# A change to a kernel

A Trainium2 kernel in raw Bass. Each change is traced through the code before it is run; then its result is given, and at the end why.

## The inputs

From the reference program:

~~~python
D_MODEL = 1024
BATCH = 1
SEQ = 256
DEPTH = 4
N_MIXERS = 3
BLK = 128
D_FF = 2816
PLE_DIM = 256
LN_EPS = 1e-5
ROPE_THETA = 10000.0
DEEPNORM_ALPHA = (2 * DEPTH) ** 0.25
DEEPNORM_BETA = (8 * DEPTH) ** -0.25
SB_HEADS = 16
SB_HEAD_DIM = 64
SWA_Q_HEADS = 16
SWA_KV_HEADS = 2
SWA_HEAD_DIM = 64
SWA_WINDOW = 128
DIL_HEADS = 16
DIL_HEAD_DIM = 64
DIL_GROUPS = ((128, 1), (512, 4), (2048, 16))
N_SB = (DEPTH + 2) // 3
N_SWA = (DEPTH + 1) // 3
N_DIL = DEPTH // 3
NEG_INF = -1e30
kernel_name = 'hybrid_interleaved_sb_swa_dilated_macaron'
_drawn_inputs = setup_inputs
def setup_inputs(seed: int = 0) -> dict:
    key = jax.random.key(seed)
    ks = jax.random.split(key, 18)
    f32 = jnp.float32
    def nrm(k, shape, scale):
        return jax.random.normal(k, shape, f32) * scale
    sb_w = SB_HEADS * SB_HEAD_DIM
    swa_in = (SWA_Q_HEADS + 2 * SWA_KV_HEADS) * SWA_HEAD_DIM
    swa_w = SWA_Q_HEADS * SWA_HEAD_DIM
    dil_in = len(DIL_GROUPS) * 3 * DIL_HEADS * DIL_HEAD_DIM
    dil_w = DIL_HEADS * DIL_HEAD_DIM
    return {
        'x': nrm(ks[0], (BATCH, SEQ, D_MODEL), 1.0),
        'p': nrm(ks[1], (DEPTH, BATCH, SEQ, PLE_DIM), 1.0),
        'ffn1_w_in': nrm(ks[2], (DEPTH, D_MODEL, 2 * D_FF), D_MODEL ** -0.5),
        'ffn1_w_out': nrm(ks[3], (DEPTH, D_FF, D_MODEL), D_FF ** -0.5 * DEEPNORM_BETA),
        'ffn2_w_in': nrm(ks[4], (DEPTH, D_MODEL, 2 * D_FF), D_MODEL ** -0.5),
        'ffn2_w_out': nrm(ks[5], (DEPTH, D_FF, D_MODEL), D_FF ** -0.5 * DEEPNORM_BETA),
        'ln_g': 1.0 + nrm(ks[6], (DEPTH, 3, D_MODEL), 0.02),
        'ln_b': nrm(ks[7], (DEPTH, 3, D_MODEL), 0.02),
        'sb_w_in': nrm(ks[8], (N_SB, D_MODEL, 3 * sb_w), D_MODEL ** -0.5),
        'sb_w_out': nrm(ks[9], (N_SB, sb_w, D_MODEL), sb_w ** -0.5 * DEEPNORM_BETA),
        'swa_w_in': nrm(ks[10], (N_SWA, D_MODEL, swa_in), D_MODEL ** -0.5),
        'swa_sinks': nrm(ks[11], (N_SWA, SWA_Q_HEADS), 0.5),
        'swa_w_out': nrm(ks[12], (N_SWA, swa_w, D_MODEL), swa_w ** -0.5 * DEEPNORM_BETA),
        'dil_w_in': nrm(ks[13], (N_DIL, D_MODEL, dil_in), D_MODEL ** -0.5),
        'dil_w_out': nrm(ks[14], (N_DIL, dil_w, D_MODEL), dil_w ** -0.5 * DEEPNORM_BETA),
        'ple_w_proj': nrm(ks[15], (DEPTH, PLE_DIM, D_MODEL), PLE_DIM ** -0.5),
        'ple_w_gate': nrm(ks[16], (DEPTH, D_MODEL, D_MODEL), D_MODEL ** -0.5),
    }
def setup_inputs(seed=0):
    import zlib
    import numpy as np
    out = dict(_drawn_inputs(seed))
    spreads = {}
    factors = {'swa_sinks': 24.833}
    for name, (base, spread) in spreads.items():
        noise = np.random.default_rng([zlib.crc32(name.encode()), seed]).standard_normal(out[name].shape)
        drawn = base * np.exp(spread * noise) if base else spread * noise
        out[name] = __import__('jax').numpy.asarray(drawn.astype(out[name].dtype))
    for name, factor in factors.items():
        out[name] = (out[name] * factor).astype(out[name].dtype)
    return out
~~~

## The kernel

This version passes the check below. Parts that the changes do not touch are left out, as marked.

~~~python
from contextlib import ExitStack
import concourse.bass as bass
from concourse import mybir
F32 = mybir.dt.float32
F32R = mybir.dt.float32r
I32 = mybir.dt.int32
ALU = mybir.AluOpType
ACT = mybir.ActivationFunctionType
P = 128
D = 1024
S = 256
NT = S // P
DEPTH = 4
FF = 2816
PLE = 256
HD = 64
HALF = 8
PAIRS = HALF // 2
ALPHA = (2 * DEPTH) ** 0.25
EPS = 1e-5
NEG = -1e30
RING = 6
LEAD = 4
UW = 1024
BLK = 512
NJ = FF // BLK
DIL = ((128, 1), (512, 4), (2048, 16))
NG = len(DIL)
CONST = {}
# ... lines 30 to 33 left out
    CONST[_name] = (_at, _at + _n)
    _at += _n
CONST_W = _at
def mixer_of(l):
    return ("sb", "swa", "dil")[l % 3]
class Signal:
    def __init__(self, sem):
        self.sem, self.place = sem, {}
    def note(self, *key):
        self.place[key] = len(self.place) + 1
    def at(self, *key):
        return self.place[key]
def triples_of(l):
    kind = mixer_of(l)
    if kind == "swa":
        return [("q", 0, 0), ("kv", 0, 0), ("attn", 0, 0), ("q", 1, 0), ("attn", 1, 0)]
    steps = []
    for hh in range(2):
        for g in range(NG if kind == "dil" else 1):
            steps += [("q", hh, g), ("k", hh, g), ("v", hh, g)]
        steps.append(("attn", hh, 0))
    return steps
def units_of(step):
    return 2 if step == "kv" else 4
def build_program(nc, A, out):
    ctx = ExitStack()
    with ctx:
        def sb(name, shape, dt=F32):
            return ctx.enter_context(nc.sbuf_tensor(name, shape, dt))
        raw = sb("raw", [P, RING, UW])
        wh = sb("wh", [P, RING, UW], F32R)
        wl = sb("wl", [P, RING, UW], F32R)
# ... lines 66 to 73 left out
        gb = sb("gb", [P, 2, D])
        consts = sb("consts", [P, CONST_W])
        ident_r = sb("ident_r", [P, P], F32R)
        kill_r = sb("kill_r", [P, 2, P], F32R)
        rsum = sb("rsum", [P, NT, 2])
        nmean = sb("nmean", [P, NT, 1])
# ... lines 80 to 84 left out
        nsink = sb("nsink", [P, 16])
# ... lines 86 to 101 left out
        eg = arena[:, 0:NT * D].rearrange("p (t n) -> p t n", t=NT)
        xn = arena[:, 0:NT * D].rearrange("p (t n) -> p t n", t=NT)
# ... lines 104 to 110 left out
        ps = ctx.enter_context(nc.psum_tensor("ps", [P, 8, BLK], F32))
# ... lines 112 to 119 left out
        def const(name):
            a, b = CONST[name]
            return consts[:, a:b]
        ident = const("ident")
        def signal(name):
            return Signal(ctx.enter_context(nc.semaphore(name)))
        def semaphore(name):
            return ctx.enter_context(nc.semaphore(name))
        landed = [semaphore(f"landed{s}") for s in range(RING)]
        hi_done = semaphore("hi_done")
        lo_done = semaphore("lo_done")
        w_used = semaphore("w_used")
        x_landed = semaphore("x_landed")
        c_landed = semaphore("c_landed")
        g_landed = semaphore("g_landed")
        b_landed = semaphore("b_landed")
        p_landed = semaphore("p_landed")
        stored = [semaphore(f"stored{t}") for t in range(NT)]
        acc_ready = signal("acc_ready")
        t_ready = signal("t_ready")
        th_done = signal("th_done")
        tl_done = signal("tl_done")
        silu_done = signal("silu_done")
        h_done = signal("h_done")
        x_new = signal("x_new")
        mean_done = signal("mean_done")
        ssq_done = signal("ssq_done")
        rstd_done = signal("rstd_done")
        tok_done = signal("tok_done")
        v_done = signal("v_done")
# ... lines 150 to 158 left out
        sig_done = signal("sig_done")
        own_act = semaphore("own_act")
        own_dve = semaphore("own_dve")
        mh_done = semaphore("mh_done")
        masks_done = semaphore("masks_done")
# ... lines 164 to 170 left out
        UNITS = u
        NST = len(stages)
        ends = {}
        def note_stream(key, i):
            for t in range(NT):
                for c in range(2):
                    t_ready.note(key, i, t, c), th_done.note(key, i, t, c), tl_done.note(key, i, t, c)
        note_stream("x", 0)
        for kind, l, i, u0, n in stages:
# ... lines 180 to 212 left out
                    th_done.note("o", i, c), tl_done.note("o", i, c)
            else:
                ends["gate", i] = u0 + 8
                t_ready.note("p", i), th_done.note("p", i), tl_done.note("p", i), sig_done.note(i)
            ends["y", i] = u0 + n
            acc_ready.note("y", i, 0), acc_ready.note("y", i, 1)
            for t in range(NT):
                x_new.note(i, t, 0), x_new.note(i, t, 1)
                if kind != "ple":
                    mean_done.note(i, t), ssq_done.note(i, t), rstd_done.note(i, t)
            if i + 1 < NST:
                note_stream("x", i + 1)
        norm_index = {i: 3 * l + ("ffn1", "mix", "ffn2").index(kind) for kind, l, i, _, _ in stages if kind != "ple"}
        def wait(eng, sig, *key):
            eng.wait_ge(sig.sem, sig.at(*key))
        def view(ring, slot, ncol):
            return ring[:, slot, :].rearrange("p (k n) -> p k n", n=ncol)
        block = ctx.enter_context(nc.Block())
        @block.sync
        def _(sp):
            st = {"u": 0}
            def load(src, rows, cols, ncol, base=None):
                u = st["u"]
                st["u"] += 1
                if u >= RING:
                    sp.wait_ge(lo_done, u - RING + 1 + (0 if base is None else base))
                nk = UW // ncol
                v = src.rearrange("(k p) n -> p k n", p=P)
                sp.dma_start(view(raw, u % RING, ncol),
                             v[:, bass.ds(rows, nk), bass.ds(cols, ncol)]).then_inc(landed[u % RING], 16)
            def ffn(l, i, win, wout):
                def block_of(j, base, first=False):
                    for k in range(0, 8, 2):
                        load(win, k, j * BLK, BLK, base)
                    if not first:
                        for k in range(2):
                            for c in range(2):
                                load(wout, j * 4 - 4 + 2 * k, c * BLK, BLK, base)
                    for k in range(0, 8, 2):
                        load(win, k, j * BLK + FF, BLK, base)
                block_of(0, None, True)
                norm_load(i)
                with sp.Fori(0, NJ - 1) as r:
                    block_of(r + 1, r * 12)
                st["u"] += 12 * (NJ - 2)
                for c in (NJ * BLK, NJ * BLK + FF):
                    for k in (0, 4):
                        load(win, k, c, 256)
                down = [(NJ * 4 - 4 + 2 * k, c) for k in range(3) for c in range(2)]
                for k, c in down[0:2] + sorted(down[2:6], key=lambda kc: kc[1]):
                    load(wout, k, c * BLK, BLK)
            def norm_load(i):
                n = norm_index[i]
                if n:
                    before = i - 1 if i - 1 in norm_index else i - 2
                    wait(sp, x_new, before, 1, 1)
                sp.dma_start(gb[:, 0, :], A["ln_g"].rearrange("l k n -> (l k) n")[n].partition_broadcast(P)).then_inc(g_landed, 16)
                sp.dma_start(gb[:, 1, :], A["ln_b"].rearrange("l k n -> (l k) n")[n].partition_broadcast(P)).then_inc(b_landed, 16)
            sp.dma_start(x[:], A["x"][0].rearrange("(t p) n -> p t n", p=P)).then_inc(x_landed, 16)
            sp.dma_start(consts[:, 0:CONST["sink"][0]], A["consts"]).then_inc(c_landed, 16)
            sp.dma_start(const("sink"), A["swa_sinks"][0].partition_broadcast(P)).then_inc(p_landed, 16)
            for kind, l, i, u0, n in stages:
                assert st["u"] == u0, (kind, st["u"], u0)
                if kind == "ffn1":
# ... lines 277 to 307 left out
            for t in range(NT):
                sp.wait_ge(stored[t], 16)
        @block.gpsimd
        def _(pool):
            pool.memset(mhalf[:], -0.5).then_inc(mh_done, 1)
            pool.wait_ge(mh_done, 1)
            for kind, l, i, u0, n in stages:
                if kind != "ple":
                    for t in range(NT):
                        wait(pool, ssq_done, i, t)
                        pool.tensor_scalar(veps[:, t, :], ssq[:, t, :], 1.0 / D, EPS, ALU.mult, ALU.add).then_inc(mh_done, 1)
                        pool.wait_ge(mh_done, 2 + 2 * norm_index[i] + t)
                        pool.tensor_tensor(rstd[:, t, :], veps[:, t, :], mhalf[:], ALU.pow).then_inc(rstd_done.sem, 1)
        @block.scalar
        def _(act):
            st = {"u": 0, "own": 0}
            def own(ins):
                st["own"] += 1
                ins.then_inc(own_act, 1)
                act.wait_ge(own_act, st["own"])
            def split(n=1, loop=None):
                for _ in range(n):
                    u = st["u"]
                    if u >= UNITS:
                        return
                    st["u"] += 1
                    du, dr = loop or (0, 0)
                    act.wait_ge(landed[u % RING], 16 * (u // RING + 1) + dr)
                    if u >= RING:
                        act.wait_ge(w_used, u - RING + 1 + du)
                    act.activation(wh[:, u % RING, :], raw[:, u % RING, :], ACT.Copy).then_inc(hi_done, 1)
            def stream_t(key, i, t):
                for c in range(2):
                    wait(act, t_ready, key, i, t, c)
                    act.activation(xh[:, 4 * c:4 * c + 4, t, :], ps[:, 2 * t + c, :].rearrange("p (k m) -> p k m", m=P),
                                   ACT.Copy).then_inc(th_done.sem, 1)
            def hidden_t(i, j, n, at, dj=0):
                act.wait_ge(t_ready.sem, t_ready.at("h", i, j) + dj)
                for t in range(NT):
                    ins = act.activation(hth[:, at:at + n, t, :], ps[:, 2 + t, 0:n * P].rearrange("p (c m) -> p c m", m=P), ACT.Copy)
                ins.then_inc(th_done.sem, 1)
# ... lines 349 to 353 left out
            def ffn(i):
                split(8 - 4)
                silu(i, 0, BLK)
                split(4)
                with act.Fori(0, NJ - 1) as r:
                    lp = (r * 12, r * 32)
                    split(3, lp)
                    hidden_t(i, 0, 4, 0, r)
                    split(2, lp)
                    silu(i, 1, BLK, r)
                    split(7, lp)
                st["u"] += 12 * (NJ - 2)
                split(2)
                hidden_t(i, NJ - 1, 4, 0)
                silu(i, NJ, 256)
                split(4)
                hidden_t(i, NJ, 2, 4)
            def boundary(kind, i):
                for t in range(NT):
                    if kind != "ple":
                        wait(act, mean_done, i, t)
                        act.activation(sq, x[:, t, :], ACT.Square, bias=nmean[:, t, :], accum_out=ssq[:, t, :]).then_inc(ssq_done.sem, 1)
                    if i + 1 < NST:
                        if t == 0:
                            split(2)
                        stream_t("x", i + 1, t)
            def copy_t(what, i, hh, g, dst):
                wait(act, t_ready, what, i, hh, g)
                n = 2 if what == "kv" else 4
                for t in range(NT):
                    ins = act.activation(dst[:, g, 0:n, t * P:(t + 1) * P],
                                         ps[:, 4 + t, 0:n * P].rearrange("p (c m) -> p c m", m=P), ACT.Copy)
                ins.then_inc(th_done.sem, 1)
            def softmax_half(kind, i, hh):
                ng = NG if kind == "dil" else 1
# ... lines 389 to 433 left out
            def mix(l, i):
                kind = mixer_of(l)
                u_out = ends["y", i] - 8
                late = []
                for n, (what, hh, g) in enumerate(triples_of(l)):
                    if what == "attn":
                        for f in late:
                            f()
                        late = []
                        if hh == 1:
                            act.wait_ge(w_used, u_out)
                            act.activation(xh[:, 0:4], o, ACT.Copy).then_inc(th_done.sem, 1)
                        stick_half(i, hh) if kind == "sb" else softmax_half(kind, i, hh)
                        wait(act, acc_ready, "o", i, hh)
                        if hh == 0:
                            act.activation(o, oall, ACT.Copy).then_inc(o_done.sem, 1)
                        else:
                            act.activation(xh[:, 4:8], oall, ACT.Copy).then_inc(th_done.sem, 1)
                        continue
                    nu = units_of(what)
                    if kind == "sb" and (what, hh) == ("q", 1):
                        late = [lambda what=what, hh=hh, g=g: copy_t(what, i, hh, g, qT)]
                        continue
                    split(nu - 1)
                    for f in late:
                        f()
                    late = []
                    split(1)
                    if what != "v":
                        late = [lambda what=what, hh=hh, g=g: copy_t(what, i, hh, g, qT if what == "q" else kT)]
                split(4)
            def ple(i):
                split(2)
                wait(act, t_ready, "p", i)
                act.activation(pth[:], ps[:, 0, :].rearrange("p (c t m) -> p c t m", c=2, t=NT), ACT.Copy).then_inc(th_done.sem, 1)
                split(4)
                act.wait_ge(w_used, ends["gate", i])
                for t in range(NT):
                    ins = act.activation(eg[:, t, :], ps[:, 4 + 2 * t:6 + 2 * t, :].rearrange("p c n -> p (c n)"), ACT.Sigmoid)
                ins.then_inc(sig_done.sem, 1)
            split(LEAD)
            for t in range(NT):
                stream_t("x", 0, t)
            act.activation(ident_r[:], ident, ACT.Copy).then_inc(masks_done, 1)
            act.activation(kill_r[:], const("kill").rearrange("p (b q) -> p b q", b=2), ACT.Copy).then_inc(masks_done, 1)
            for kind, l, i, u0, n in stages:
                assert st["u"] == u0 + LEAD, (kind, st["u"], u0)
                if kind in ("ffn1", "ffn2"):
                    ffn(i)
                elif kind == "mix":
                    mix(l, i)
                else:
                    ple(i)
                split(2)
                boundary(kind, i)
        @block.vector
        def _(dve):
            st = {"u": 0, "own": 0}
            def own(ins):
                st["own"] += 1
                ins.then_inc(own_dve, 1)
                dve.wait_ge(own_dve, st["own"])
            def split(n=1, du=0):
                for _ in range(n):
                    u = st["u"]
                    if u >= UNITS:
                        return
                    st["u"] += 1
                    dve.wait_ge(hi_done, u + 1 + du)
                    dve.tensor_tensor(wl[:, u % RING, :], raw[:, u % RING, :], wh[:, u % RING, :].bitcast(F32),
                                      ALU.subtract).then_inc(lo_done, 1)
            def stream_t(key, i, t):
                for c in range(2):
                    wait(dve, th_done, key, i, t, c)
                    dve.tensor_tensor(xl[:, 4 * c:4 * c + 4, t, :], ps[:, 2 * t + c, :].rearrange("p (k m) -> p k m", m=P),
                                      xh[:, 4 * c:4 * c + 4, t, :].bitcast(F32), ALU.subtract).then_inc(tl_done.sem, 1)
            def hidden_t(i, j, n, at, dj=0):
                dve.wait_ge(th_done.sem, th_done.at("h", i, j) + dj)
                for t in range(NT):
                    ins = dve.tensor_tensor(htl[:, at:at + n, t, :], ps[:, 2 + t, 0:n * P].rearrange("p (c m) -> p c m", m=P),
                                            hth[:, at:at + n, t, :].bitcast(F32), ALU.subtract)
                ins.then_inc(tl_done.sem, 1)
# ... lines 516 to 521 left out
            def ffn(i):
                split(8)
                hidden(i, 0, BLK)
                with dve.Fori(0, NJ - 1) as r:
                    split(3, r * 12)
                    hidden_t(i, 0, 4, 0, r)
                    split(9, r * 12)
                    hidden(i, 1, BLK, r)
                st["u"] += 12 * (NJ - 2)
                split(2)
                hidden_t(i, NJ - 1, 4, 0)
                split(2)
                hidden(i, NJ, 256)
                split(2)
                hidden_t(i, NJ, 2, 4)
            def y_wait(kind, i, t, c):
                if t == 0:
                    wait(dve, acc_ready, "y", i, c)
                else:
                    dve.wait_ge(w_used, ends["y", i] - (0 if c else 1 if kind == "ple" else 2))
            def residual(kind, i, t, c):
                y_wait(kind, i, t, c)
                h = slice(c * BLK, (c + 1) * BLK)
                return dve.scalar_tensor_tensor(x[:, t, h], x[:, t, h], ALPHA, ps[:, 4 + 2 * t + c, :], ALU.mult, ALU.add,
                                                accum_out=rsum[:, t, c:c + 1])
            def center(i, t, ins):
                own(ins)
                dve.tensor_scalar(nmean[:, t, :], rsum[:, t, 0:1], rsum[:, t, 1:2], -1.0 / D, ALU.add, ALU.mult).then_inc(mean_done.sem, 1)
                wait(dve, mean_done, i, t)
                if t == 0:
                    dve.wait_ge(g_landed, 16 * (norm_index[i] + 1))
                    dve.wait_ge(b_landed, 16 * (norm_index[i] + 1))
                return dve.scalar_tensor_tensor(xn[:, t, :], x[:, t, :], nmean[:, t, :], gb[:, 0, :], ALU.add, ALU.mult)
            def scale(i, t):
                wait(dve, rstd_done, i, t)
                for c in range(2):
                    h = slice(c * BLK, (c + 1) * BLK)
                    dve.scalar_tensor_tensor(x[:, t, h], xn[:, t, h], rstd[:, t, :], gb[:, 1, h], ALU.mult,
                                             ALU.add).then_inc(x_new.sem, 1)
            def embed(i, t):
                for c in range(2):
                    if t == 0 and c == 0:
                        wait(dve, sig_done, i)
                    y_wait("ple", i, t, c)
                    h = slice(c * BLK, (c + 1) * BLK)
                    own(dve.tensor_tensor(eg[:, t, h], eg[:, t, h], ps[:, 2 * t + c, :], ALU.mult))
                    dve.tensor_tensor(x[:, t, h], x[:, t, h], eg[:, t, h], ALU.add).then_inc(x_new.sem, 1)
            def boundary(kind, i):
                more = i + 1 < NST
                if kind == "ple":
                    for t in range(NT):
                        embed(i, t)
                        if t == 0:
                            split(2)
                        if more:
                            stream_t("x", i + 1, t)
                    return
                residual(kind, i, 0, 0)
                own(center(i, 0, residual(kind, i, 0, 1)))
                split(1)
                scale(i, 0)
                split(1)
                stream_t("x", i + 1, 0)
                residual(kind, i, 1, 0)
                own(center(i, 1, residual(kind, i, 1, 1)))
                scale(i, 1)
                stream_t("x", i + 1, 1)
            def rotate(dst, bank, n, cs, t):
                c, s, ns = (const(k)[:, t * 32:(t + 1) * 32].unsqueeze(1).broadcast_to((P, n, 32)) for k in cs)
                v = ps[:, bank, 0:n * HD].rearrange("p (h w d) -> p h w d", w=2, d=32)
                a = ra[:, 0:n * HD].rearrange("p (h w d) -> p h w d", w=2, d=32)
                b = rb[:, 0:n * HD].rearrange("p (h w d) -> p h w d", w=2, d=32)
                for w in range(2):
                    dve.tensor_tensor(a[:, :, w, :], v[:, :, w, :], c, ALU.mult)
                dve.tensor_tensor(b[:, :, 0, :], v[:, :, 1, :], ns, ALU.mult)
                own(dve.tensor_tensor(b[:, :, 1, :], v[:, :, 0, :], s, ALU.mult))
                for d in dst:
                    ins = dve.tensor_tensor(d, ra[:, 0:n * HD].rearrange("p (h d) -> p h d", d=HD),
                                            rb[:, 0:n * HD].rearrange("p (h d) -> p h d", d=HD), ALU.add)
                own(ins)
                return ins
# ... lines 603 to 670 left out
            def mix(l, i):
                kind = mixer_of(l)
                for what, hh, g in triples_of(l):
                    if what == "attn":
                        if hh == 1:
                            wait(dve, th_done, "o", i, 0)
                            dve.tensor_tensor(xl[:, 0:4], o, xh[:, 0:4].bitcast(F32), ALU.subtract).then_inc(tl_done.sem, 1)
                        stick_half(i, hh) if kind == "sb" else softmax_half(kind, i, hh)
                        if hh == 1:
                            wait(dve, th_done, "o", i, 1)
                            dve.tensor_tensor(xl[:, 4:8], oall, xh[:, 4:8].bitcast(F32), ALU.subtract).then_inc(tl_done.sem, 1)
                        continue
                    if not (kind == "sb" and (what, hh) == ("q", 1)):
                        split(units_of(what))
                    tokens(kind, what, i, hh, g)
                split(4)
            def ple(i):
                split(2)
                wait(dve, th_done, "p", i)
                dve.tensor_tensor(ptl[:], ps[:, 0, :].rearrange("p (c t m) -> p c t m", c=2, t=NT), pth[:].bitcast(F32),
                                  ALU.subtract).then_inc(tl_done.sem, 1)
                split(4)
            dve.wait_ge(c_landed, 16)
            dve.wait_ge(p_landed, 16)
            dve.tensor_scalar(nsink[:], const("sink"), -1.0, None, ALU.mult)
            split(LEAD)
            for t in range(NT):
                stream_t("x", 0, t)
            for kind, l, i, u0, n in stages:
                assert st["u"] == u0 + LEAD, (kind, st["u"], u0)
                if kind in ("ffn1", "ffn2"):
                    ffn(i)
                elif kind == "mix":
                    mix(l, i)
# ... lines 705 to 709 left out
        def _(pe):
# ... lines 711 to 717 left out
            def unit(u, t, bank, chunk0, ncol, ah, al, start, stop):
                nk = UW // ncol
                for k in range(nk):
                    ins = three(ps[:, bank, 0:ncol], ah[:, chunk0 + k, t, :], al[:, chunk0 + k, t, :], u, k, ncol,
                                start and k == 0, stop and k == nk - 1)
                return ins
            def ready(u, du=0):
                pe.wait_ge(lo_done, u + 1 + du)
            def run(items, by_tile, between=None, du=0, y=(), before=None):
                u = st["u"]
                st["u"] += len(items)
                if by_tile:
                    for t in range(NT):
                        if t and between:
                            between()
                        for n, it in enumerate(items):
                            if t == 0:
                                ready(u + n, du)
                            if before:
                                before(t, n)
                            ins = unit(u + n, t, *it(t))
                            if t == NT - 1:
                                ins.then_inc(w_used, 1)
                            elif n in y:
                                ins.then_inc(acc_ready.sem, 1)
                else:
                    for n, it in enumerate(items):
                        ready(u + n, du)
                        for t in range(NT):
                            if before:
                                before(t, n)
                            ins = unit(u + n, t, *it(t))
                        ins.then_inc(w_used, 1)
            def transposes(src, n, bank, t, at=0):
                for c in range(n):
                    ins = pe.transpose(ps[:, bank + c // 4, (c % 4) * P:(c % 4 + 1) * P], src[:, at + c * P:at + (c + 1) * P], ident)
                return ins
            def stream_t(key, i, t):
                for c in range(2):
                    if i:
                        wait(pe, x_new, i - 1, t, c)
                    else:
                        pe.wait_ge(x_landed, 16)
                    transposes(x[:, t, :], 4, 2 * t + c, t, c * BLK).then_inc(t_ready.sem, 1)
            def y_items(nunits, ah, al, banks=lambda t, c: 4 + 2 * t + c, n0=0, chunk0=0, first=True, last=True):
                items = []
                for n in range(nunits):
                    k, c = n // 2, n % 2
                    items.append(lambda t, k=k, c=c: (banks(t, c), chunk0 + 2 * k, BLK, ah, al, first and k == 0,
                                                      last and k == nunits // 2 - 1))
                return items
            def col_items(pair, ncol, ah=xh, al=xl):
                nk = UW // ncol
                n = 8 // nk
                return [lambda t, m=m: (pair + t, m * nk, ncol, ah, al, m == 0, m == n - 1) for m in range(n)]
            def hidden_t(i, j, n, dj=0):
                pe.wait_ge(h_done.sem, h_done.at(i, j) + dj)
                for t in range(NT):
                    ins = transposes(hb[:, t, :], n, 2 + t, t)
                ins.then_inc(t_ready.sem, 1)
            def halves(key, i, first_of_half):
                def f(t, n):
                    if n == 0:
                        wait(pe, tl_done, key, i, t, 0)
                    if n == first_of_half:
                        wait(pe, tl_done, key, i, t, 1)
                return f
            def second(i, key="x"):
                return lambda: stream_t(key, i, 1)
            def ffn(i):
                stream_t("x", i, 0)
                run(col_items(0, BLK), True, second(i), before=halves("x", i, 2))
                run(col_items(2, BLK), False)
                def block_of(j, dj, first):
                    du = 12 * dj
                    g = col_items(0, BLK)
                    pe.wait_ge(silu_done.sem, silu_done.at(i, j - 1) + dj)
                    run(g[0:3], False, du=du)
                    hidden_t(i, j - 1, 4, dj)
                    run(g[3:4], False, du=du)
                    pe.wait_ge(tl_done.sem, tl_done.at("h", i, j - 1) + dj)
                    run(y_items(4, hth, htl, first=first, last=False), False, du=du)
                    run(col_items(2, BLK), False, du=du)
                block_of(1, 0, True)
                with pe.Fori(0, NJ - 2) as r:
                    block_of(2, r, False)
                st["u"] += 12 * (NJ - 3)
                g = col_items(0, 256)
                wait(pe, silu_done, i, NJ - 1)
                run(g[0:1], False)
                hidden_t(i, NJ - 1, 4)
                run(g[1:2], False)
                wait(pe, tl_done, "h", i, NJ - 1)
                run(col_items(2, 256), False)
                down = y_items(4, hth, htl, first=False, last=False)
                run(down[0:1], False)
                hidden_t(i, NJ, 2)
                run(down[1:2], False)
                last = y_items(2, hth, htl, chunk0=4, first=False)
                run([down[2], last[0], down[3], last[1]], True, y=(1, 3),
                    before=lambda t, n: wait(pe, tl_done, "h", i, NJ) if (t, n) == (0, 1) else None)
            def attn_z(i, hh, h, t, ng, kc):
                pb = HD * (h % 2)
                for g in range(ng):
                    bank = 0 if t == 0 else 4 + (g * 256) // BLK
                    at = (g * (t + 1) * P) % BLK
                    ins = pe.matmul(ps[:, bank, at:at + (t + 1) * P], qT[pb:pb + HD, g, h // 2, t * P:(t + 1) * P],
                                    kT[pb:pb + HD, g, h // 2 if kc is None else kc, 0:(t + 1) * P], start=True, stop=True)
                ins.then_inc(acc_ready.sem, 1)
            def softmax_half(kind, i, hh):
                ng = NG if kind == "dil" else 1
# ... lines 829 to 838 left out
                def av(h):
                    for t in range(NT):
                        wait(pe, eT_done, i, hh, h, t)
                        m, n = 0, ng * (t + 1)
                        for g in range(ng):
                            for kb in range(t + 1):
                                v = vv[:, g, kb, h * HD:(h + 1) * HD] if kind == "dil" else vv[:, 0, kb, hh * HD:(hh + 1) * HD]
                                pb = HD * (h % 2)
                                ins = pe.matmul(opair(h)[pb:pb + HD, t * P:(t + 1) * P], v, eT[:, t * ng + m, :],
                                                start=m == 0, stop=m == n - 1)
                                m += 1
                    return ins
# ... lines 851 to 859 left out
            def stick_half(i, hh, filler):
# ... lines 861 to 876 left out
                def av(h):
                    wait(pe, a_done, i, hh, h)
                    for m in range(2):
                        a = sa[:, h % 2, m, :]
                        c = slice((2 * h + m) * HD, (2 * h + m + 1) * HD)
                        out_ = opair(2 * h)[HD * m:HD * (m + 1), :]
                        pe.matmul(out_, vv[:, 0, 0, c], a[:, 0:S], start=True, stop=False)
                        ins = pe.matmul(out_[:, P:S], vv[:, 0, 1, c], a[:, S:S + P], start=False, stop=True)
                    return ins
# ... lines 886 to 905 left out
                av(2)
                av(3).then_inc(acc_ready.sem, 1)
            def mix(l, i):
                kind = mixer_of(l)
                stream_t("x", i, 0)
                pending = None
                steps = triples_of(l)
                def head_t(what, hh, g):
                    wait(pe, tok_done, what, i, hh, g)
                    for t in range(NT):
                        ins = transposes(qk[:, t, :], 2 if what == "kv" else 4, 4 + t, t)
                    ins.then_inc(t_ready.sem, 1)
                first = True
                filled = False
                used = {}
                copied = None
                for what, hh, g in steps:
# ... lines 923 to 954 left out
                    used[pair] = (i, hh, g) if what == "v" else (what, i, hh, g)
                    items = col_items(pair, 256 if what == "kv" else BLK)
                    if first:
                        run(items, True, second(i), before=halves("x", i, 2))
                        first = False
                    else:
                        run(items[:-1], False)
                        if pending:
                            if copied:
                                wait(pe, th_done, *copied)
                            head_t(*pending)
                            copied = (pending[0], i, pending[1], pending[2])
                            pending = None
                        run(items[-1:], False)
                    if what != "v":
                        pending = (what, hh, g)
                wait(pe, tl_done, "o", i, 0)
                y = y_items(8, xh, xl)
                run(y[0:4], False)
                wait(pe, tl_done, "o", i, 1)
                run([y[4], y[6], y[5], y[7]], True, y=(1, 3))
            def ple(l, i):
                stream_t("x", i, 0)
                y = y_items(8, xh, xl)
                run(y[0:4], True, second(i), before=halves("x", i, 3))
                pe.wait_ge(p_landed, 16 * (l + 2))
                for t in range(NT):
                    for c in range(2):
                        ins = pe.transpose(ps[:, 0, (2 * c + t) * P:(2 * c + t + 1) * P], pin[:, t, c * P:(c + 1) * P], ident)
                ins.then_inc(t_ready.sem, 1)
                run(y[4:6], False)
                pr = y_items(2, pth, ptl, banks=lambda t, c: 2 * t + c)
                run(y[6:8], False)
                wait(pe, tl_done, "p", i)
                run(pr, True, y=(0, 1))
            pe.wait_ge(c_landed, 16)
            for kind, l, i, u0, n in stages:
                assert st["u"] == u0, (kind, st["u"], u0)
                if kind in ("ffn1", "ffn2"):
                    ffn(i)
                elif kind == "mix":
# ... lines 996 to 1008 left out
    kill = np.where(p < q, 0.0, NEG)
    put("kill", np.concatenate([kill, kill], 1))
    key = np.arange(S)[None, :]
# ... lines 1012 to 1024 left out
_INS = ['x', 'p', 'ffn1_w_in', 'ffn1_w_out', 'ffn2_w_in', 'ffn2_w_out', 'ln_g', 'ln_b', 'sb_w_in', 'sb_w_out',
        'swa_w_in', 'swa_sinks', 'swa_w_out', 'dil_w_in', 'dil_w_out', 'ple_w_proj', 'ple_w_gate']
def kernel(**inputs):
# ... lines 1028 to 1035 left out
    for name in _INS + ["consts"]:
        a = arrays[f"in_{name}"]
        aps[name] = nc.dram_tensor(f"in_{name}", a.shape, mybir.dt.from_np(a.dtype), kind="ExternalInput").ap()
    out = nc.dram_tensor("out_dram", (1, S, D), F32, kind="ExternalOutput").ap()
# ... lines 1040 to 1043 left out
~~~

## The check

Each version is built for the chip and then run in the instruction-level simulator with its race detector on. The run must end, and the outputs must be finite and agree with the reference within bounds. A version can fail by a data race, a semaphore race, a deadlock, NaN or inf, wrong values, a read of memory that it has not written, or a refusal by the build. The simulator fills memory that was never written with NaN and refuses most reads of bytes that still belong to an earlier tile.

## Change 1, to the kernel above

~~~diff
--- before.py
+++ after.py
@@ -129,7 +129,8 @@
         hi_done = semaphore("hi_done")
         lo_done = semaphore("lo_done")
         w_used = semaphore("w_used")
-        x_landed = semaphore("x_landed")
+        x_landed = [semaphore(f"x_landed{t}") for t in range(NT)]
+        i_landed = semaphore("i_landed")
         c_landed = semaphore("c_landed")
         g_landed = semaphore("g_landed")
         b_landed = semaphore("b_landed")
@@ -143,6 +144,7 @@
         h_done = signal("h_done")
         x_new = signal("x_new")
         mean_done = signal("mean_done")
+        xn_done = signal("xn_done")
         ssq_done = signal("ssq_done")
         rstd_done = signal("rstd_done")
         tok_done = signal("tok_done")
@@ -213,13 +215,15 @@
                     th_done.note("o", i, c), tl_done.note("o", i, c)
             else:
                 ends["gate", i] = u0 + 8
-                t_ready.note("p", i), th_done.note("p", i), tl_done.note("p", i), sig_done.note(i)
+                t_ready.note("p", i), th_done.note("p", i), tl_done.note("p", i), acc_ready.note("gate", i)
+                for t in range(NT):
+                    sig_done.note(i, t)
             ends["y", i] = u0 + n
             acc_ready.note("y", i, 0), acc_ready.note("y", i, 1)
             for t in range(NT):
                 x_new.note(i, t, 0), x_new.note(i, t, 1)
                 if kind != "ple":
-                    mean_done.note(i, t), ssq_done.note(i, t), rstd_done.note(i, t)
+                    mean_done.note(i, t), xn_done.note(i, t), ssq_done.note(i, t), rstd_done.note(i, t)
             if i + 1 < NST:
                 note_stream("x", i + 1)
         norm_index = {i: 3 * l + ("ffn1", "mix", "ffn2").index(kind) for kind, l, i, _, _ in stages if kind != "ple"}
@@ -244,6 +248,8 @@
                 def block_of(j, base, first=False):
                     for k in range(0, 8, 2):
                         load(win, k, j * BLK, BLK, base)
+                        if first and i == 0 and k == 2:
+                            load_x(1)
                     if not first:
                         for k in range(2):
                             for c in range(2):
@@ -251,6 +257,9 @@
                     for k in range(0, 8, 2):
                         load(win, k, j * BLK + FF, BLK, base)
                 block_of(0, None, True)
+                if i == 0:
+                    sp.dma_start(consts[:, P:CONST["sink"][0]], A["consts"][:, P:]).then_inc(c_landed, 16)
+                    sp.dma_start(const("sink"), A["swa_sinks"][0].partition_broadcast(P)).then_inc(p_landed, 16)
                 norm_load(i)
                 with sp.Fori(0, NJ - 1) as r:
                     block_of(r + 1, r * 12)
@@ -261,6 +270,8 @@
                 down = [(NJ * 4 - 4 + 2 * k, c) for k in range(3) for c in range(2)]
                 for k, c in down[0:2] + sorted(down[2:6], key=lambda kc: kc[1]):
                     load(wout, k, c * BLK, BLK)
+            def load_x(t):
+                sp.dma_start(x[:, t, :], A["x"][0].rearrange("(t p) n -> p t n", p=P)[:, t, :]).then_inc(x_landed[t], 16)
             def norm_load(i):
                 n = norm_index[i]
                 if n:
@@ -268,9 +279,8 @@
                     wait(sp, x_new, before, 1, 1)
                 sp.dma_start(gb[:, 0, :], A["ln_g"].rearrange("l k n -> (l k) n")[n].partition_broadcast(P)).then_inc(g_landed, 16)
                 sp.dma_start(gb[:, 1, :], A["ln_b"].rearrange("l k n -> (l k) n")[n].partition_broadcast(P)).then_inc(b_landed, 16)
-            sp.dma_start(x[:], A["x"][0].rearrange("(t p) n -> p t n", p=P)).then_inc(x_landed, 16)
-            sp.dma_start(consts[:, 0:CONST["sink"][0]], A["consts"]).then_inc(c_landed, 16)
-            sp.dma_start(const("sink"), A["swa_sinks"][0].partition_broadcast(P)).then_inc(p_landed, 16)
+            sp.dma_start(ident, A["consts"][:, 0:P]).then_inc(i_landed, 16)
+            load_x(0)
             for kind, l, i, u0, n in stages:
                 assert st["u"] == u0, (kind, st["u"], u0)
                 if kind == "ffn1":
@@ -318,6 +328,12 @@
                         pool.tensor_scalar(veps[:, t, :], ssq[:, t, :], 1.0 / D, EPS, ALU.mult, ALU.add).then_inc(mh_done, 1)
                         pool.wait_ge(mh_done, 2 + 2 * norm_index[i] + t)
                         pool.tensor_tensor(rstd[:, t, :], veps[:, t, :], mhalf[:], ALU.pow).then_inc(rstd_done.sem, 1)
+                        if t == 0:
+                            u = u0 + n + LEAD - 2
+                            pool.wait_ge(hi_done, u + 1)
+                            pool.wait_ge(lo_done, u)
+                            pool.tensor_tensor(wl[:, u % RING, :], raw[:, u % RING, :], wh[:, u % RING, :].bitcast(F32),
+                                               ALU.subtract).then_inc(lo_done, 1)
         @block.scalar
         def _(act):
             st = {"u": 0, "own": 0}
@@ -369,12 +385,17 @@
                 split(4)
                 hidden_t(i, NJ, 2, 4)
             def boundary(kind, i):
+                if kind == "ple":
+                    split(1)
+                    act.wait_ge(w_used, ends["gate", i])
+                    sigmoid(i, 1)
+                    split(1)
                 for t in range(NT):
                     if kind != "ple":
                         wait(act, mean_done, i, t)
                         act.activation(sq, x[:, t, :], ACT.Square, bias=nmean[:, t, :], accum_out=ssq[:, t, :]).then_inc(ssq_done.sem, 1)
                     if i + 1 < NST:
-                        if t == 0:
+                        if t == 0 and kind != "ple":
                             split(2)
                         stream_t("x", i + 1, t)
             def copy_t(what, i, hh, g, dst):
@@ -467,22 +488,33 @@
                 wait(act, t_ready, "p", i)
                 act.activation(pth[:], ps[:, 0, :].rearrange("p (c t m) -> p c t m", c=2, t=NT), ACT.Copy).then_inc(th_done.sem, 1)
                 split(4)
-                act.wait_ge(w_used, ends["gate", i])
-                for t in range(NT):
-                    ins = act.activation(eg[:, t, :], ps[:, 4 + 2 * t:6 + 2 * t, :].rearrange("p c n -> p (c n)"), ACT.Sigmoid)
-                ins.then_inc(sig_done.sem, 1)
-            split(LEAD)
-            for t in range(NT):
-                stream_t("x", 0, t)
-            act.activation(ident_r[:], ident, ACT.Copy).then_inc(masks_done, 1)
-            act.activation(kill_r[:], const("kill").rearrange("p (b q) -> p b q", b=2), ACT.Copy).then_inc(masks_done, 1)
+                wait(act, acc_ready, "gate", i)
+                sigmoid(i, 0)
+            def sigmoid(i, t):
+                act.activation(eg[:, t, :], ps[:, 4 + 2 * t:6 + 2 * t, :].rearrange("p c n -> p (c n)"),
+                               ACT.Sigmoid).then_inc(sig_done.sem, 1)
+            split(1)
+            stream_t("x", 0, 0)
+            split(3)
+            stream_t("x", 0, 1)
             for kind, l, i, u0, n in stages:
                 assert st["u"] == u0 + LEAD, (kind, st["u"], u0)
+                if i == 1:
+                    act.wait_ge(c_landed, 16)
+                    act.wait_ge(p_landed, 16)
+                    act.activation(ident_r[:], ident, ACT.Copy).then_inc(masks_done, 1)
+                    act.activation(kill_r[:], const("kill").rearrange("p (b q) -> p b q", b=2), ACT.Copy).then_inc(masks_done, 1)
                 if kind in ("ffn1", "ffn2"):
+                    act.preload_act_table(ACT.Silu)
                     ffn(i)
                 elif kind == "mix":
+                    if mixer_of(l) == "sb":
+                        act.preload_act_table_set("natural_log_exp_and_others")
+                    else:
+                        act.preload_act_table(ACT.Exp)
                     mix(l, i)
                 else:
+                    act.preload_act_table(ACT.Sigmoid)
                     ple(i)
                 split(2)
                 boundary(kind, i)
@@ -551,8 +583,10 @@
                 if t == 0:
                     dve.wait_ge(g_landed, 16 * (norm_index[i] + 1))
                     dve.wait_ge(b_landed, 16 * (norm_index[i] + 1))
-                return dve.scalar_tensor_tensor(xn[:, t, :], x[:, t, :], nmean[:, t, :], gb[:, 0, :], ALU.add, ALU.mult)
+                dve.scalar_tensor_tensor(xn[:, t, :], x[:, t, :], nmean[:, t, :], gb[:, 0, :], ALU.add,
+                                         ALU.mult).then_inc(xn_done.sem, 1)
             def scale(i, t):
+                wait(dve, xn_done, i, t)
                 wait(dve, rstd_done, i, t)
                 for c in range(2):
                     h = slice(c * BLK, (c + 1) * BLK)
@@ -560,8 +594,8 @@
                                              ALU.add).then_inc(x_new.sem, 1)
             def embed(i, t):
                 for c in range(2):
-                    if t == 0 and c == 0:
-                        wait(dve, sig_done, i)
+                    if c == 0:
+                        wait(dve, sig_done, i, t)
                     y_wait("ple", i, t, c)
                     h = slice(c * BLK, (c + 1) * BLK)
                     own(dve.tensor_tensor(eg[:, t, h], eg[:, t, h], ps[:, 2 * t + c, :], ALU.mult))
@@ -577,13 +611,14 @@
                             stream_t("x", i + 1, t)
                     return
                 residual(kind, i, 0, 0)
-                own(center(i, 0, residual(kind, i, 0, 1)))
+                center(i, 0, residual(kind, i, 0, 1))
+                residual(kind, i, 1, 0)
+                scale(i, 0)
+                stream_t("x", i + 1, 0)
+                center(i, 1, residual(kind, i, 1, 1))
+                st["u"] += 1
+                dve.wait_ge(lo_done, st["u"])
                 split(1)
-                scale(i, 0)
-                split(1)
-                stream_t("x", i + 1, 0)
-                residual(kind, i, 1, 0)
-                own(center(i, 1, residual(kind, i, 1, 1)))
                 scale(i, 1)
                 stream_t("x", i + 1, 1)
             def rotate(dst, bank, n, cs, t):
@@ -690,14 +725,16 @@
                 dve.tensor_tensor(ptl[:], ps[:, 0, :].rearrange("p (c t m) -> p c t m", c=2, t=NT), pth[:].bitcast(F32),
                                   ALU.subtract).then_inc(tl_done.sem, 1)
                 split(4)
-            dve.wait_ge(c_landed, 16)
-            dve.wait_ge(p_landed, 16)
-            dve.tensor_scalar(nsink[:], const("sink"), -1.0, None, ALU.mult)
-            split(LEAD)
-            for t in range(NT):
-                stream_t("x", 0, t)
+            split(1)
+            stream_t("x", 0, 0)
+            split(3)
+            stream_t("x", 0, 1)
             for kind, l, i, u0, n in stages:
                 assert st["u"] == u0 + LEAD, (kind, st["u"], u0)
+                if i == 1:
+                    dve.wait_ge(c_landed, 16)
+                    dve.wait_ge(p_landed, 16)
+                    own(dve.tensor_scalar(nsink[:], const("sink"), -1.0, None, ALU.mult))
                 if kind in ("ffn1", "ffn2"):
                     ffn(i)
                 elif kind == "mix":
@@ -723,18 +760,16 @@
                 return ins
             def ready(u, du=0):
                 pe.wait_ge(lo_done, u + 1 + du)
-            def run(items, by_tile, between=None, du=0, y=(), before=None):
+            def run(items, by_tile, du=0, y=(), before=None):
                 u = st["u"]
                 st["u"] += len(items)
                 if by_tile:
                     for t in range(NT):
-                        if t and between:
-                            between()
                         for n, it in enumerate(items):
+                            if before:
+                                before(t, n)
                             if t == 0:
                                 ready(u + n, du)
-                            if before:
-                                before(t, n)
                             ins = unit(u + n, t, *it(t))
                             if t == NT - 1:
                                 ins.then_inc(w_used, 1)
@@ -757,7 +792,7 @@
                     if i:
                         wait(pe, x_new, i - 1, t, c)
                     else:
-                        pe.wait_ge(x_landed, 16)
+                        pe.wait_ge(x_landed[t], 16)
                     transposes(x[:, t, :], 4, 2 * t + c, t, c * BLK).then_inc(t_ready.sem, 1)
             def y_items(nunits, ah, al, banks=lambda t, c: 4 + 2 * t + c, n0=0, chunk0=0, first=True, last=True):
                 items = []
@@ -775,18 +810,24 @@
                 for t in range(NT):
                     ins = transposes(hb[:, t, :], n, 2 + t, t)
                 ins.then_inc(t_ready.sem, 1)
-            def halves(key, i, first_of_half):
+            def opening(i, half1):
                 def f(t, n):
                     if n == 0:
-                        wait(pe, tl_done, key, i, t, 0)
-                    if n == first_of_half:
-                        wait(pe, tl_done, key, i, t, 1)
+                        wait(pe, tl_done, "x", i, t, 0)
+                    if n == half1:
+                        wait(pe, tl_done, "x", i, t, 1)
+                    if (t, n) == (0, 3):
+                        stream_t("x", i, 1)
                 return f
-            def second(i, key="x"):
-                return lambda: stream_t(key, i, 1)
+            def closing(i, more=None):
+                def f(t, n):
+                    if more:
+                        more(t, n)
+                    if (t, n) == (1, 3) and i + 1 < NST:
+                        stream_t("x", i + 1, 0)
+                return f
             def ffn(i):
-                stream_t("x", i, 0)
-                run(col_items(0, BLK), True, second(i), before=halves("x", i, 2))
+                run(col_items(0, BLK), True, before=opening(i, 2))
                 run(col_items(2, BLK), False)
                 def block_of(j, dj, first):
                     du = 12 * dj
@@ -815,7 +856,7 @@
                 run(down[1:2], False)
                 last = y_items(2, hth, htl, chunk0=4, first=False)
                 run([down[2], last[0], down[3], last[1]], True, y=(1, 3),
-                    before=lambda t, n: wait(pe, tl_done, "h", i, NJ) if (t, n) == (0, 1) else None)
+                    before=closing(i, lambda t, n: wait(pe, tl_done, "h", i, NJ) if (t, n) == (0, 1) else None))
             def attn_z(i, hh, h, t, ng, kc):
                 pb = HD * (h % 2)
                 for g in range(ng):
@@ -907,7 +948,6 @@
                 av(3).then_inc(acc_ready.sem, 1)
             def mix(l, i):
                 kind = mixer_of(l)
-                stream_t("x", i, 0)
                 pending = None
                 steps = triples_of(l)
                 def head_t(what, hh, g):
@@ -955,7 +995,7 @@
                     used[pair] = (i, hh, g) if what == "v" else (what, i, hh, g)
                     items = col_items(pair, 256 if what == "kv" else BLK)
                     if first:
-                        run(items, True, second(i), before=halves("x", i, 2))
+                        run(items, True, before=opening(i, 2))
                         first = False
                     else:
                         run(items[:-1], False)
@@ -972,23 +1012,25 @@
                 y = y_items(8, xh, xl)
                 run(y[0:4], False)
                 wait(pe, tl_done, "o", i, 1)
-                run([y[4], y[6], y[5], y[7]], True, y=(1, 3))
+                run([y[4], y[6], y[5], y[7]], True, y=(1, 3), before=closing(i))
             def ple(l, i):
-                stream_t("x", i, 0)
                 y = y_items(8, xh, xl)
-                run(y[0:4], True, second(i), before=halves("x", i, 3))
+                run(y[0:4], True, before=opening(i, 4))
                 pe.wait_ge(p_landed, 16 * (l + 2))
                 for t in range(NT):
                     for c in range(2):
                         ins = pe.transpose(ps[:, 0, (2 * c + t) * P:(2 * c + t + 1) * P], pin[:, t, c * P:(c + 1) * P], ident)
                 ins.then_inc(t_ready.sem, 1)
+                wait(pe, tl_done, "x", i, 1, 1)
                 run(y[4:6], False)
                 pr = y_items(2, pth, ptl, banks=lambda t, c: 2 * t + c)
-                run(y[6:8], False)
                 wait(pe, tl_done, "p", i)
-                run(pr, True, y=(0, 1))
-            pe.wait_ge(c_landed, 16)
+                run(y[6:8] + pr, True, y=(1, 2, 3), before=closing(i))
+            pe.wait_ge(i_landed, 16)
+            stream_t("x", 0, 0)
             for kind, l, i, u0, n in stages:
+                if i == 1:
+                    pe.wait_ge(c_landed, 16)
                 assert st["u"] == u0, (kind, st["u"], u0)
                 if kind in ("ffn1", "ffn2"):
                     ffn(i)
~~~

### Trace

1. The hunks in order.
   - Semaphores: `x_landed` becomes two, and `i_landed` and `xn_done` are new.
   - Notes: `acc_ready.note("gate", i)`, `sig_done.note(i, t)`, `xn_done.note(i, t)`.
   - SP: ident columns 0:P load first, then x tile 0. x tile 1 follows two weight units; the other consts and the sink follow eight.
   - Pool: after `rstd` of t=0 it writes `wl` of unit u0+n+LEAD-2 and increments `lo_done`.
   - ACT: sigmoid per tile, masks moved to i==1, act table preloads.
   - DVE: boundary reordered, one split skipped, `nsink` moved to i==1.
   - PE: `opening` streams x tile 1 at (0,3); `closing` streams the next x tile 0 at (1,3); the ple runs are merged.

2. Startup. PE waits `i_landed`, then `x_landed[0]`, and transposes into banks 0,1. ACT and DVE split unit 0, stream t=0, split units 1 to 3, then stream t=1. PE passes (0,0) with `tl_done` x,0,0 and unit 0, then units 1 and 2. At (0,3) it waits `x_landed[1]`, which SP issues after units 0 and 1 with no wait before it. `load_x` is defined before the stage loop calls `ffn`. No cycle appears.

3. Who writes ident before ACT copies it to `ident_r`? ACT waits `c_landed` and `p_landed`, not `i_landed`. ACT has, however, passed `t_ready` waits, and PE raised those after `pe.wait_ge(i_landed, 16)`. Ident is therefore ordered through PE. Kill and sink come under `c_landed` and `p_landed`, waited at i==1. DVE and PE wait `c_landed` there too, and the printed stage 0 uses only ident. That ident occupies columns 0:P lies in the omitted constants lines, so it is not decided here.

4. Can two engines race on `lo_done`? Let u = u0+n+2. DVE's previous splits bring it to u. Pool waits `hi_done >= u+1` and `lo_done >= u`, then raises it to u+1. DVE does `st["u"] += 1` and waits `lo_done >= u+1` before its next `split(1)`. The increments are totally ordered. For units, ACT is at u0+n+2 after the main `split(2)`, and its boundary `split(2)` takes u and u+1, so the indices agree. DVE's matching pre-boundary split is in omitted lines, but the unchanged assertion at stage start fixes the count.

5. Is Pool's access to the slot safe? ACT waited `landed` and `w_used >= u-5` before writing `wh`, so `hi_done` carries both the raw load and PE's last read of the old `wl`. SP reloads raw only after `lo_done >= u+1`. The operands are all SBUF, which GpSimd may use; the Trainium skill bars it only from PSUM. The partition split is elementwise, so the Q7 cores do not read one another's partitions.

6. The ffn and mix boundary against `closing`. Could PE wait at (1,3) for something that needs its own last unit?
   - Before (1,3), `w_used` has reached u0+n-1.
   - DVE `residual(1,0)` needs ends-2 = u0+n-2, given by item 1 at t=1.
   - `scale(0)` needs `rstd`, which needs `ssq`, which needs `mean_done`; ACT's Square t=0 depends only on that.
   - ACT's two splits need `w_used` u0+n-3 and u0+n-2, both met.

   PE therefore gets `x_new` for tile 0. DVE `residual(1,1)` waits for ends after that. The cycle does not exist.

7. Does the early stream overwrite live `xh` or `xl`? In mix the last unit reads `ah[:, chunk, 1, :]`, while ACT and DVE write index t=0. All t=0 matmuls precede the transposes, and the Trainium skill says MATMULs complete in program order, so `t_ready` covers those reads. The slices are disjoint.

8. Banks. `closing` writes banks 0,1 while y accumulates in 4 to 7. In ple, banks 0,1 hold the projection of t=0. `embed` finishes each read through `own` before `x_new` of that half, and PE waits for that half, so bank c is free. At `opening` (0,3), x tile 1 enters banks 2,3. The printed ffn t=0 group uses bank 0 and ple uses 4,5. Mix's pair choice is partly left out, but the old stream between tiles also entered banks 2,3 after the t=0 group was formed.

9. The ple counts. The merged items are y6, y7, p0, p1 with `y=(1, 2, 3)`. At t=0 these raise gate, y 0 and y 1, matching the note order. At gate, banks 4,5 hold all four k steps. `sigmoid(i, 1)` waits `w_used` u0+8, which is t=1 item 1. During sigmoid 0 PE touches 0,1,6,7; during sigmoid 1 it touches 2,3,0,1. There is no shared bank.

10. Does `opening(i, 4)` lose the half-1 wait? n never reaches 4. y[0:4] covers chunks 0 to 3, which is half 0 only. Before y[4:6] stands `wait(pe, tl_done, "x", i, 1, 1)`, the largest count, covering both tiles. The pin transposes into bank 0 come after `tl_done` for tile 0 half 0.

11. ple liveness. ACT's units u0+10 and u0+11 need `w_used` u0+5 and u0+6, from the y[4:6] run. u0+12 needs u0+7 and u0+13 needs u0+8, both given at t=1 before (1,3). DVE's `embed(i,0)` needs only t=0 work; its `split(2)` then follows ACT. The last stage skips the stream through `i + 1 < NST`. The waits are met.

12. The DVE reorder. `xn_done` replaces the removed `own` around center, and `scale` waits on it. `own` still covers the residual before the mean. `gb` reload waits `x_new(...,1,1)`, which follows both. `x` is rewritten only after `rstd`, hence after Square. `nsink` is followed by `own`. A wait is present for each dependency.

13. `p_landed` is shared by the sink and pin loads; the pin load is in omitted lines. DVE's wait of 16 at i==1 precedes all later splits, so a load in the ple stage is ordered behind it. The preload calls cannot be resolved from these lines; the Trainium skill's table sets include `natural_log_exp_and_others`.

14. Weighing. No fault was found on any schedule. The riskiest new access is Pool's write of `wl` with its `lo_done` increment, closed by `pool.wait_ge(lo_done, u)` and `dve.wait_ge(lo_done, st["u"])`. What remains is the omitted ident offset, the pin load and the preload names. A pass is forecast.

Verdict before the run: it passes the check (chance of passing: 82 in 100).

### Result

The version passed the check.

## Why change 1 passed

A near version was refused by the build:

~~~text
ValueError: I-1735: Engine Pool is invalid for TensorScalarPtr instruction. Must be DVE. A scalar_tensor_tensor runs only on the Vector engine (DVE), and the compiler refuses the program. Use nc.vector.scalar_tensor_tensor
  line 1049, in kernel: build_program(nc, aps, out)
  line 310, in build_program: @block.gpsimd
  line 319, in _: pool.scalar_tensor_tensor(xn[:, t, BLK:D], x[:, t, BLK:D], nmean[:, t, :], gb[:, 0, BLK:D], ALU.add, ALU.mult)
~~~

From that version to this one (the hunks that bear on the fault; 17 others are left out):

~~~diff
--- before.py
+++ after.py
@@ -315,11 +325,14 @@
                 if kind != "ple":
                     for t in range(NT):
-                        wait(pool, mean_done, i, t)
-                        pool.wait_ge(g_landed, 16 * (norm_index[i] + 1))
-                        pool.scalar_tensor_tensor(xn[:, t, BLK:D], x[:, t, BLK:D], nmean[:, t, :], gb[:, 0, BLK:D], ALU.add, ALU.mult)
                         wait(pool, ssq_done, i, t)
                         pool.tensor_scalar(veps[:, t, :], ssq[:, t, :], 1.0 / D, EPS, ALU.mult, ALU.add).then_inc(mh_done, 1)
                         pool.wait_ge(mh_done, 2 + 2 * norm_index[i] + t)
                         pool.tensor_tensor(rstd[:, t, :], veps[:, t, :], mhalf[:], ALU.pow).then_inc(rstd_done.sem, 1)
+                        if t == 0:
+                            u = u0 + n + LEAD - 2
+                            pool.wait_ge(hi_done, u + 1)
+                            pool.wait_ge(lo_done, u)
+                            pool.tensor_tensor(wl[:, u % RING, :], raw[:, u % RING, :], wh[:, u % RING, :].bitcast(F32),
+                                               ALU.subtract).then_inc(lo_done, 1)
         @block.scalar
         def _(act):
@@ -555,6 +584,8 @@
                     dve.wait_ge(g_landed, 16 * (norm_index[i] + 1))
                     dve.wait_ge(b_landed, 16 * (norm_index[i] + 1))
-                dve.scalar_tensor_tensor(xn[:, t, 0:BLK], x[:, t, 0:BLK], nmean[:, t, :], gb[:, 0, 0:BLK], ALU.add, ALU.mult)
+                dve.scalar_tensor_tensor(xn[:, t, :], x[:, t, :], nmean[:, t, :], gb[:, 0, :], ALU.add,
+                                         ALU.mult).then_inc(xn_done.sem, 1)
             def scale(i, t):
+                wait(dve, xn_done, i, t)
                 wait(dve, rstd_done, i, t)
                 for c in range(2):
~~~

The rule comes from the message: "A scalar_tensor_tensor runs only on the Vector engine (DVE)". The near version gave Pool half of the normalised tile, `pool.scalar_tensor_tensor(xn[:, t, BLK:D], ...)`. The build refused it, so nothing ran. In the passing version DVE computes all of it with `dve.scalar_tensor_tensor(xn[:, t, :], ...).then_inc(xn_done.sem, 1)`.

Pool still receives extra work at the boundary, but as `pool.tensor_tensor(..., ALU.subtract)` on SBUF operands. Pool already used `tensor_tensor` for `rstd` in the kernel before the change. The GPSIMD page treats that instruction as ordinary and forbids PSUM.

The remaining risk of that line is two engines raising `lo_done`. By the code, Pool waits `hi_done` at u + 1 and `lo_done` at u. DVE counts the unit with `st["u"] += 1` and waits `lo_done` at u + 1 before its own next split. The counts therefore follow one order, and the slot's load and the last read of the old `wl` lie behind `hi_done`. The near version says nothing about this ordering: its Pool block lacks this write, which the diff adds, and the build stopped before any run. The simulator's pass covers it there; a chip was not run.

The trace in hindsight. Steps 4, 5 and 6 decided it: `lo_done` has one order, Pool's operands are in SBUF, and `closing` makes no cycle. Step 5 tested memory and ordering, but not whether Pool accepts the opcode, which is what the near version got wrong.

Step 9 is false in "During sigmoid 0 PE touches 0,1,6,7": nothing printed holds the third item of tile 1 behind that sigmoid, so bank 2 belongs in the list. Sigmoid 0 reads banks 4 and 5, so the conclusion stands.

Steps 3, 4, 8 and 13 leaned on left-out lines: the place of ident, DVE's split before the boundary, the mix banks, the pin load. Step 13 also left the preload names open. The pass settles these for the check.

To carry over. When a change moves elementwise work to Pool, check the instruction itself against what that engine accepts, then operand memory; `tensor_tensor` was accepted here and `scalar_tensor_tensor` was not. When Pool also takes over one increment of a counted semaphore, check that both engines wait around that count.
